# A change to a kernel

A Trainium2 kernel in Tile. Each change is traced through the code before it is run; then its result is given, and at the end why.

## The inputs

From the reference program:

~~~python
D_MODEL = 2048
BATCH = 1
SEQ = 256
DEPTH = 1
EPS = 1e-6
GLA_HEADS = 8
GLA_DV = D_MODEL // 2 // GLA_HEADS
GLA_DK = GLA_DV // 2
GLA_GATE_RANK = 16
GLA_GATE_NORMALIZER = 16.0
GLA_CHUNK = 64
MOBA_HEADS = 8
MOBA_HEAD_DIM = D_MODEL // 2 // MOBA_HEADS
MOBA_BLOCK = 256
MOBA_TOPK = 3
MOBA_QCHUNK = 32
ROPE_THETA = 500000.0
ROPE_DIMS = MOBA_HEAD_DIM // 4
PEER_HEADS = 8
PEER_N_KEYS = 128
PEER_N_EXPERTS = PEER_N_KEYS * PEER_N_KEYS
PEER_QUERY_DIM = 256
PEER_TOPK = 16
PEER_TOKEN_CHUNK = 128
IN_SPLITS = (GLA_HEADS * GLA_DK, GLA_HEADS * GLA_DK, GLA_HEADS * GLA_DV, GLA_HEADS * GLA_DV, GLA_GATE_RANK,
             MOBA_HEADS * MOBA_HEAD_DIM, MOBA_HEADS * MOBA_HEAD_DIM, MOBA_HEADS * MOBA_HEAD_DIM)
IN_WIDTH = sum(IN_SPLITS)
MIX_WIDTH = GLA_HEADS * GLA_DV + MOBA_HEADS * MOBA_HEAD_DIM
kernel_name = "hybrid_gla_moba_peer_adaln"
_drawn_inputs = setup_inputs
def setup_inputs(seed: int = 0) -> dict:
    key = jax.random.key(seed)
    ks = jax.random.split(key, 16)
    D = D_MODEL
    nrm = lambda k, shape, s: jax.random.normal(k, shape, jnp.float32) * s
    return {
        "x": nrm(ks[0], (BATCH, SEQ, D), 1.0),
        "c": nrm(ks[1], (BATCH, D), 1.0),
        "positions": jnp.broadcast_to(jnp.arange(SEQ, dtype=jnp.int32)[None, :], (BATCH, SEQ)),
        "w_ada": nrm(ks[2], (D, 6 * D), 0.5 * D ** -0.5),
        "b_ada": nrm(ks[3], (6 * D,), 0.01),
        "norm1_g": 1.0 + nrm(ks[4], (D,), 0.02),
        "w_in": nrm(ks[5], (D, IN_WIDTH), D ** -0.5),
        "gla_w_a2": nrm(ks[6], (GLA_GATE_RANK, GLA_HEADS * GLA_DK), GLA_GATE_RANK ** -0.5),
        "gla_b_a": nrm(ks[7], (GLA_HEADS * GLA_DK,), 0.1),
        "gla_norm_g": 1.0 + nrm(ks[8], (GLA_DV,), 0.02),
        "moba_q_norm_g": 1.0 + nrm(ks[9], (MOBA_HEAD_DIM,), 0.02),
        "moba_k_norm_g": 1.0 + nrm(ks[10], (MOBA_HEAD_DIM,), 0.02),
        "w_out": nrm(ks[11], (MIX_WIDTH, D), MIX_WIDTH ** -0.5),
        "norm2_g": 1.0 + nrm(ks[12], (D,), 0.02),
        "peer_w_q": nrm(ks[13], (D, PEER_HEADS * PEER_QUERY_DIM), D ** -0.5),
        "peer_sub_keys": nrm(ks[14], (PEER_HEADS, 2, PEER_N_KEYS, PEER_QUERY_DIM // 2), (PEER_QUERY_DIM // 2) ** -0.5),
        "peer_u": nrm(jax.random.fold_in(ks[15], 0), (PEER_N_EXPERTS, D), D ** -0.5),
        "peer_v": nrm(jax.random.fold_in(ks[15], 1), (PEER_N_EXPERTS, D), 1.0),
    }
def setup_inputs(seed=0):
    import zlib
    import numpy as np
    out = dict(_drawn_inputs(seed))
    spreads = {}
    factors = {'norm1_g': 3.979,
     'gla_b_a': 3.576,
     'gla_norm_g': 16.518,
     'moba_q_norm_g': 23.573,
     'moba_k_norm_g': 8.0,
     'norm2_g': 8.0}
    for name, (base, spread) in spreads.items():
        noise = np.random.default_rng([zlib.crc32(name.encode()), seed]).standard_normal(out[name].shape)
        drawn = base * np.exp(spread * noise) if base else spread * noise
        out[name] = __import__('jax').numpy.asarray(drawn.astype(out[name].dtype))
    for name, factor in factors.items():
        out[name] = (out[name] * factor).astype(out[name].dtype)
    return out
~~~

## The kernel

This version passes the check below. Parts that the changes do not touch are left out, as marked.

~~~python
import math
from contextlib import ExitStack
import numpy as np
import concourse.bass as bass
import concourse.tile as tile
from concourse import mybir
from concourse._compat import with_exitstack
F32 = mybir.dt.float32
F32R = mybir.dt.float32r
F16 = mybir.dt.float16
I32 = mybir.dt.int32
U32 = mybir.dt.uint32
AF = mybir.ActivationFunctionType
OP = mybir.AluOpType
AX = mybir.AxisListType
PSUM = bass.MemoryType.PSUM
D = 2048
T = 256
KB = D // 128
EPS = 1e-6
NJ = 128
GROUPS = ((0, 16), (16, 24))
DENSE = 40
HEAD = 4
AHEAD = 16
EARLY = 4
ATLAST = 1
ROOM = 8
IDLE = 1
START = 2
SPLITS = 3
LOADS = 7
EARLYX = 4
WFIRST = 5
WMORE = 2
ON_V = (121,)
ANGLES = 12
SMALL = 2
FIRST_COLS = ((0, 2), (16, 2), (2, 2), (18, 2))
FIRSTS = (7, 20, 41, 54)
ROPES = (65, 66, 69, 73)
ATTENDS = (76, 79, 79, 83, 85, 86)
GLA = 90
SILU = 98
GATE = 104
RESID = 111
LEAD = -30
SLOPE = 20
MORE = 42
GATE_SCALE = 4096.0
NEG = -3.0e38
MASKED = -1.0e30
def _pieces(value, bits, n):
    out, rest = [], value
    for _ in range(n - 1):
        e = math.floor(math.log2(abs(rest)))
        step = 2.0 ** (e - bits + 1)
        p = math.trunc(rest / step) * step
        out.append(p)
        rest -= p
    out.append(float(np.float32(rest)))
    return out
@with_exitstack
def hybrid_layer(ctx, tc, x, c, pos, w_ada0, w_ada, w_gate, b_cols, n1g, w_in, w_ga, wa2, ba, gla_g, q_g, k_g,
                 w_out, n2g, w_q, keys, u, v, out, dbg=None):
    nc = tc.nc
    V, S, G, P = nc.vector, nc.scalar, nc.gpsimd, nc.tensor
    consts = ctx.enter_context(tc.tile_pool(name="consts", bufs=1))
    hTp = ctx.enter_context(tc.tile_pool(name="hTp", bufs=4))
    dram = ctx.enter_context(tc.tile_pool(name="dram", bufs=1, space=bass.MemoryType.DRAM))
    ctx.enter_context(tc.manual_schedule(engines={mybir.EngineType.SP}))
    def dump(name, ap):
        if dbg and name in dbg:
            nc.sync.dma_start(out=dbg[name], in_=ap)
    def const(shape, dtype, name):
        return consts.tile(shape, dtype, name=name)
    ccol = const([128, KB], F32, "ccol")
    jp = const([128, 128], F32, "jp")
    G.iota(jp, pattern=[[1, 128]], base=0, channel_multiplier=-1, allow_small_or_imprecise_dtypes=True)
    ident = const([128, 128], F32, "ident")
    V.tensor_scalar(ident, jp, 0.0, None, op0=OP.is_equal)
# ... lines 82 to 84 left out
    G.iota(io128, pattern=[[1, 128]], base=0, channel_multiplier=0, allow_small_or_imprecise_dtypes=True)
    io16 = const([128, 16], F32, "io16")
    G.iota(io16, pattern=[[1, 16]], base=0, channel_multiplier=0, allow_small_or_imprecise_dtypes=True)
    nhalf = const([128, 16], F32, "nhalf")
    V.memset(nhalf, -0.5)
    bcol = const([128, 96], F32, "bcol")
    ncol = const([128, 2, KB], F32, "ncol")
    mod = const([128, 96], F32, "mod")
    acol = const([128, 2, KB], F32, "acol")
    posi = const([128, 2], I32, "posi")
    place = const([128, 2, 128], U32, "place")
    worth = const([128, 2, 128], F32, "worth")
    spread = [dram.tile([NJ - DENSE + 1, 128, 128], F32, name=f"spread{tt}") for tt in range(2)]
    def load(src, pool, width=2048):
        raw = pool.tile([128, width], F32, name="raw")
        if len(src.shape) == 3:
            nc.sync.dma_start(out=raw.rearrange("p (b n) -> p b n", b=src.shape[1]), in_=src)
        else:
            nc.sync.dma_start(out=raw, in_=src)
        return raw
    def rstd_of(pool, ss, n, width, tag):
        r = pool.tile([128, n], F32, name=tag, tag=tag)
        G.tensor_scalar(r, ss, 1.0 / width, EPS, op0=OP.mult, op1=OP.add)
        G.tensor_tensor(r, r, nhalf[:, :n], op=OP.pow)
        return r
    clock = {"PE": 0.0}
    def pe(out, lhs, rhs, **kw):
        clock["PE"] += rhs.free_size() / 1000 * (0.422 if rhs.dtype == F32R else 0.836)
        P.matmul(out, lhs, rhs, **kw)
    def mm3(ps, lh, ll, rh, rl, start, stop):
        pe(ps, lh, rh, start=start, stop=False)
        pe(ps, lh, rl, start=False, stop=False)
        pe(ps, ll, rh, start=False, stop=stop)
    sc = const([128, KB], F32, "sc")
    def ada_step(ch, b, acc, raw):
        for k in range(2):
            kb = 2 * b + k
            w = raw[:, 512 * k:512 * (k + 1)]
            if kb == 0:
                V.tensor_scalar(acc, w, sc[:, 0:1], None, op0=OP.mult)
            else:
                V.scalar_tensor_tensor(acc, w, sc[:, kb:kb + 1], acc, op0=OP.mult, op1=OP.add)
    def ada_end(ch, acc, ps):
        with tc.high_priority():
            mod_of(4 * ch, 4, acc, ps)
    def mod_of(m, n, acc, ps):
        for k in range(n):
            pe(ps[:, k:k + 1], acc[:, 128 * k:128 * (k + 1)], ones[:, 0:1], start=True, stop=True)
        V.tensor_tensor(mod[:, m:m + n], ps[:, 0:n], bcol[:, m:m + n], op=OP.add)
    def split_hi(r, pool=None, tag="hl"):
        t = (pool or hlp).tile([128, 2, 1024], F32R, name="hl", tag=tag)
        S.activation(t[:, 0], r, AF.Copy)
        return t
    def split_lo(r, t, eng):
        eng.tensor_tensor(t[:, 1], r, t[:, 0].bitcast(F32), op=OP.subtract)
        return t
    def split(r, eng):
        return split_lo(r, split_hi(r), eng)
    def shifted(k0, n, zT, which):
        full = w4([128, n, T], "full")
        for k in range(n):
            V.tensor_scalar(full[:, k], zT[:, k], acol[:, which, k0 + k:k0 + k + 1],
                            mod[:, 48 * which + k0 + k:48 * which + k0 + k + 1], op0=OP.mult, op1=OP.add)
        return full
    def hi_of(full, t=None, k0=0, n=4):
        if t is None:
            t = hTp.tile([128, 2, 4, T], F32R, name="hT")
        S.activation(t[:, 0, k0:k0 + n], full, AF.Copy)
        return t
    def lo_of(full, t, k0=0, n=4):
        V.tensor_tensor(t[:, 1, k0:k0 + n], full, t[:, 0, k0:k0 + n].bitcast(F32), op=OP.subtract)
        return t
    def a_cols(which, k0, n=4):
        V.scalar_tensor_tensor(acol[:, which, k0:k0 + n], mod[:, 48 * which + 16 + k0:48 * which + 16 + k0 + n],
                               1.0, ncol[:, which, k0:k0 + n], op0=OP.add, op1=OP.mult)
    front = ExitStack()
    pj = ctx.enter_context(tc.tile_pool(name="pj", bufs=1))
    rawp = ctx.enter_context(tc.tile_pool(name="rawp", bufs=6))
    hlp = ctx.enter_context(tc.tile_pool(name="hl1", bufs=4))
    adap = front.enter_context(tc.tile_pool(name="adap", bufs=3))
    c1 = front.enter_context(tc.tile_pool(name="c1", bufs=1))
    wk = front.enter_context(tc.tile_pool(name="wk", bufs=2))
    psA = front.enter_context(tc.tile_pool(name="psA", bufs=2, space=PSUM))
    def w4(shape, name, dtype=F32):
        return wk.tile(shape, dtype, name=name, tag="w4", bufs=3)
    def w2(shape, name, dtype=F32):
        return wk.tile(shape, dtype, name=name, tag="w2", bufs=3)
    def mm_ps(name="mm"):
        return psA.tile([128, 512], F32, name=name, tag="mm", bufs=3)
    def tp_ps(name="tp"):
        return psA.tile([128, 512], F32, name=name, tag="tp", bufs=2)
    def at_ps(name="at"):
        return psA.tile([128, 512], F32, name=name, tag="at", bufs=2)
    def big(name, slot):
        return pj.tile([128, 2048], F32, name=name, tag=f"pj{slot}")
    EN = mybir.EngineType
    ordered = ExitStack()
    ordered.enter_context(tc.manual_schedule(engines={EN.PE, EN.DVE, EN.Activation, EN.Pool}))
    def pair_of(name):
        t = hTp.tile([128, 2, 2048], F32, name=name, tag="x2", bufs=1)
        return [t[:, 0], t[:, 1]]
    nc.sync.dma_start(out=ccol, in_=c)
    chunks = [0, 4, 1, 5, 2, 6, 3, 7, 8, 9, 10, 11, 12, 16, 13, 17, 14, 18, 15, 19]
    groups = list(FIRST_COLS) + [(4 * ch, 4) for ch in chunks[2:]]
    columns = [(g, b) for g, (_, n) in enumerate(groups) for b in range(2 * n)]
    coming, due, ada = [], [], {"loaded": 0, "done": 0}
    def ada_load():
        if ada["loaded"] < len(columns):
            g, b = columns[ada["loaded"]]
            m, n = groups[g]
            coming.append((load((w_ada0[g, b] if n == 2 else w_ada[m // 4, b]), adap, 1024), m, n, b))
            ada["loaded"] += 1
    def ada_op():
        if not coming:
            return
        raw, m, n, b = coming.pop(0)
        w, nk = 128 * n, 8 // n
        if b == 0:
            ada["acc"] = psA.tile([128, 512], F32, name="acc", tag="acc", bufs=1)
        acc = ada["acc"][:, 0:w]
        for k in range(nk):
            kb = nk * b + k
            part = raw[:, w * k:w * (k + 1)]
            if kb == 0:
                V.tensor_scalar(acc, part, sc[:, 0:1], None, op0=OP.mult)
            elif kb < KB - 1:
                V.scalar_tensor_tensor(acc, part, sc[:, kb:kb + 1], acc, op0=OP.mult, op1=OP.add)
            else:
                total = adap.tile([128, 512], F32, name="total", bufs=2)
                V.scalar_tensor_tensor(total[:, 0:w], part, sc[:, kb:kb + 1], acc, op0=OP.mult, op1=OP.add)
                due.append((m, n, total))
        ada["done"] += 1
        ada_load()
    def ada_ends():
        while due:
            m, n, total = due.pop(0)
            mod_of(m, n, total, tp_ps("ada_ps"))
    def ada_until(n):
        while ada["done"] < n:
            ada_op()
            if len(due) == 2:
                ada_ends()
        ada_ends()
# ... lines 228 to 234 left out
    raws, parts = [], []
    def w_load():
        if len(raws) < len(weights_in):
            kind, q, n, i = weights_in[len(raws)][:4]
            raws.append(load(w_in[n, q, i] if kind == "in" else w_out[q, n, i // 2, i % 2], rawp, 1024))
    def w_split(eng=G):
        if len(parts) < len(weights_in):
            parts.append(split(raws[len(parts)], eng))
# ... lines 243 to 251 left out
    cmask = c1.tile([128, 128], F32, name="cmask")
    V.tensor_scalar(cmask, jp, 0.0, MASKED, op0=OP.is_gt, op1=OP.mult)
    low = c1.tile([128, 128], F32, name="low")
    V.tensor_scalar(low, jp, 0.0, 0.0625, op0=OP.is_ge, op1=OP.mult)
    V.memset(low[0:64, 64:128], 0.0)
    upp = c1.tile([128, 128], F32, name="upp")
    V.tensor_scalar(upp, jp, 0.0, 0.0625, op0=OP.is_lt, op1=OP.mult)
    V.memset(upp[64:128, 0:64], 0.0)
    allow = c1.tile([128, 128], U32, name="allow")
    V.tensor_scalar(allow, low, 0.0, None, op0=OP.is_gt)
    chunk_of = c1.tile([128, 2], F32, name="chunk_of")
# ... lines 263 to 265 left out
    ss = [wk.tile([128, 2], F32, name="ssh") for _ in range(2)]
    for i in range(START):
        ada_op()
    for tt in range(2):
# ... lines 270 to 272 left out
    for tt in range(2):
        V.tensor_tensor(ss[tt][:, 0:1], ss[tt][:, 0:1], ss[tt][:, 1:2], op=OP.add)
        for _ in range(2 - 2 * tt):
            ada_op()
        rs.append(rstd_of(wk, ss[tt][:, 0:1], 1, D, "rs"))
    for tt in range(2):
        S.activation(xs[tt], xs[tt], AF.Copy, scale=rs[tt])
    zTt = [hTp.tile([128, 2048], F32, name=name, tag="hT") for name in ("zTa", "zTb")]
    def turn_x(p2s):
        for p2 in p2s:
            ps = tp_ps()
            for k in range(2):
                for tt in range(2):
                    kb = 2 * p2 + k
                    P.transpose(ps[:, 256 * k + 128 * tt:256 * k + 128 * (tt + 1)], xs[tt][:, 128 * kb:128 * (kb + 1)], ident)
            S.activation(zTt[p2 // 4][:, 512 * (p2 % 4):512 * (p2 % 4 + 1)], ps, AF.Copy)
            yield
    for _ in turn_x(range(EARLYX)):
# ... lines 291 to 296 left out
    def first_h(q, k0=0, n=4):
        ada_until(16 * q + 4 * (k0 + n))
        yield
        a_cols(0, 4 * q + k0, n)
        zT4 = zTt[q // 2][:, 1024 * (q % 2):1024 * (q % 2 + 1)].rearrange("p (k t) -> p k t", k=4)
        full = shifted(4 * q + k0, n, zT4[:, k0:k0 + n], 0)
        yield
        h1[q] = hi_of(full, h1[q], k0, n)
        yield
        lo_of(full, h1[q], k0, n)
    def run(gen):
        for _ in gen:
            pass
    for _ in range(WMORE):
# ... lines 311 to 314 left out
    wa2t = c1.tile([32, 512], F32, name="wa2t")
    glag = c1.tile([128, 128], F32, name="glag")
    qkg = c1.tile([128, 2, 32], F32, name="qkg")
    qkcol = c1.tile([128, 2], F32, name="qkcol")
# ... lines 319 to 323 left out
    gahl = c1.tile([128, 2, KB * 16], F32R, name="gahl")
    ga = c1.tile([128, 2, 16], F32, name="ga")
    def small_loads():
        D_ = nc.sync
# ... lines 328 to 334 left out
        for tt in range(2):
# ... lines 336 to 343 left out
    cs = c1.tile([128, 2, 2, 16], F32, name="cs")
    tabs = c1.tile([128, 2, 2, 4, 16], F32, name="tabs")
    freq = c1.tile([128, 16], F32, name="freq")
# ... lines 347 to 349 left out
    posf = c1.tile([128, 2], F32, name="posf")
    ang = c1.tile([128, 2, 2, 16], F32, name="ang")
    kk = c1.tile([128, 2, 2, 16], F32, name="kk")
    magic = 1.5 * 2.0 ** 23
    def reduce_by(a, k, period, bits, n):
        V.tensor_scalar(k, a, 1.0 / period, magic, op0=OP.mult, op1=OP.add)
        V.tensor_scalar(k, k, magic, None, op0=OP.subtract)
        for p in _pieces(period, bits, n):
            V.scalar_tensor_tensor(a, k, -p, a, op0=OP.mult, op1=OP.add)
# ... lines 359 to 378 left out
    held = {}
    def project(q, n, hf, group, part):
        first, last = (q, hf) == group[0], (q, hf) == group[-1]
        if first:
# ... lines 383 to 385 left out
        for tt in range(2):
# ... lines 387 to 416 left out
    mixm = [hTp.tile([128, 2, 4, T], F32R, name="mixm", tag="hT") for _ in range(2)]
    scale = 128.0 ** -0.5
    def rope(tt, i):
# ... lines 420 to 424 left out
        ss8 = wk.tile([128, 8], F32, name="ss8")
# ... lines 426 to 448 left out
    def attend(tt, h0):
# ... lines 450 to 461 left out
        mx = wk.tile([128, nh], F32, name="mx")
        V.tensor_reduce(mx, sm, AX.X, OP.max, negate=True)
        yield
        den = wk.tile([128, nh], F32, name="den")
# ... lines 466 to 489 left out
    gaT = c1.tile([32, T], F32, name="gaT")
    V.memset(gaT, 1.0)
    mixg = []
    def gate_silu():
        for tt in range(2):
            g2 = gg[:, 1024 * tt:1024 * (tt + 1)]
            S.activation(g2, g2, AF.Silu)
        yield
        for tt in range(2):
            g3 = gg[:, 1024 * tt:1024 * (tt + 1)].rearrange("p (h d) -> p h d", h=8)
            V.tensor_tensor(g3, g3, glag[:, None, :].to_broadcast([128, 8, 128]), op=OP.mult)
            yield
    def gla():
        pgT = tp_ps("pgT")
        for tt in range(2):
# ... lines 505 to 512 left out
        for tt in range(2):
            pe(pz[tt], gaT[0:17, 128 * tt:128 * (tt + 1)], wa2t[0:17], start=True, stop=True)
        yield
        for tt in range(2):
# ... lines 517 to 519 left out
        for tt in range(2):
# ... lines 521 to 523 left out
        for tt in range(2):
# ... lines 525 to 527 left out
        for tt in range(2):
            pe(pb[tt], low, quarter(tt, 0), start=True, stop=True)
        yield
        for tt in range(2):
# ... lines 532 to 535 left out
        for tt in range(2):
# ... lines 537 to 539 left out
        for tt in range(2):
# ... lines 541 to 543 left out
        for tt in range(2):
            S.activation(quarter(tt, 3), pu[tt], AF.Exp)
        for tt in range(2):
# ... lines 547 to 558 left out
        decs = wk.tile([128, 2, 8], F32, name="dec")
        for tt in range(2):
# ... lines 561 to 566 left out
        before = [states[0][:, 0], states[0][:, 1], states[1][:, 0], states[1][:, 1]]
        V.memset(before[0], 0.0)
        pas = []
        def scores(tt, par):
            pa = at_ps("pa")
            qdT, kdT = gTT[:, 1024 * tt:1024 * tt + 512], gTT[:, 1024 * tt + 512:1024 * (tt + 1)]
            rows = slice(64 * par, 64 * par + 64)
            for h in range(4):
                cols = slice(128 * h, 128 * (h + 1))
                pe(pa[:, cols], kdT[rows, cols], qdT[rows, cols], start=True, stop=True)
            return pa
        def masked(tt, par, pa):
            am = quarter(tt, par)
            V.memset(am, 0.0)
            V.copy_predicated(am.rearrange("p (h l) -> p h l", h=4), allow[:, None, :].to_broadcast([128, 4, 128]),
                              pa.rearrange("p (h l) -> p h l", h=4))
        def update(cc):
            tt, trow = cc // 2, slice(64 * (cc % 2), 64 * (cc % 2 + 1))
            pup = tp_ps("pup")
            for hh in range(8):
                rows = slice(64 * (hh % 2), 64 * (hh % 2) + 64)
                pe(pup[rows, 128 * (hh // 2):128 * (hh // 2 + 1)], quarter(tt, 3)[trow, 64 * hh:64 * (hh + 1)],
                         gv[trow, 1024 * tt + 128 * hh:1024 * tt + 128 * (hh + 1)], start=True, stop=True)
            return pup
        def updated(cc, pup):
            for hp in range(4):
                hs, dc = slice(128 * hp, 128 * (hp + 1)), 2 * hp + cc % 2
                V.scalar_tensor_tensor(before[cc + 1][:, hs], before[cc][:, hs], decs[:, cc // 2, dc:dc + 1], pup[:, hs],
                                       op0=OP.mult, op1=OP.add)
        def read(tt):
            qdT = gTT[:, 1024 * tt:1024 * tt + 512]
            po_ = [at_ps("po0"), at_ps("po1")]
            for hh in range(8):
                par, slot = hh % 2, hh // 2
                rows, ocol = slice(64 * par, 64 * par + 64), slice(128 * slot, 128 * (slot + 1))
                for cc in range(2):
                    pe(po_[par][64 * cc:64 * (cc + 1), ocol], qdT[rows, 128 * slot + 64 * cc:128 * slot + 64 * (cc + 1)],
                             before[2 * tt + cc][rows, ocol], start=True, stop=False)
                pe(po_[par][:, ocol], quarter(tt, par)[:, 128 * slot:128 * (slot + 1)],
                         gv[:, 1024 * tt + 128 * hh:1024 * tt + 128 * (hh + 1)], start=False, stop=True)
            return po_
        def taken(tt, po_):
            oo = w4([128, 8, 128], "oo")
            sq = ges[tt][:, 0:1024].rearrange("p (h d) -> p h d", h=8)
            for par in range(2):
                o3 = po_[par].rearrange("p (h d) -> p h d", h=4)
                S.activation(oo.rearrange("p (h b) d -> p b h d", b=2)[:, par], o3, AF.Copy)
                S.activation(sq.rearrange("p (h b) d -> p b h d", b=2)[:, par], o3, AF.Square)
            return oo, sq
        def normed(tt, oo, sq):
            ss8 = wk.tile([128, 8], F32, name="ss8")
# ... lines 618 to 621 left out
            yield
            V.tensor_tensor(oo, oo, r[:, :, None].to_broadcast([128, 8, 128]), op=OP.mult)
            yield
            for h4 in range(2):
# ... lines 626 to 628 left out
                p3 = ps.rearrange("p (h t) -> p h t", h=4)
                ts = slice(128 * tt, 128 * (tt + 1))
                S.activation(mixg[h4][:, 0, :, ts], p3, AF.Copy)
                V.tensor_tensor(mixg[h4][:, 1, :, ts], p3, mixg[h4][:, 0, :, ts].bitcast(F32), op=OP.subtract)
# ... lines 633 to 647 left out
        mixg.extend(hTp.tile([128, 2, 4, T], F32R, name="mixg", tag="hT") for _ in range(2))
# ... lines 649 to 671 left out
    ssx = c1.tile([128, 2, 4], F32, name="ssx")
    x2 = pair_of("x2")
    gate1 = []
    def gate_one():
        ada_until(96)
        gate1.append(big("gate1", 3))
        for q in range(4):
            dg = w2([128, 512], "dg")
            for k in range(4):
                V.tensor_scalar(dg[:, 128 * k:128 * (k + 1)], ident, mod[:, 32 + 4 * q + k:33 + 4 * q + k], None, op0=OP.mult)
            yield
            ps = tp_ps("g1")
            pe(ps, ones, dg, start=True, stop=True)
            S.activation(gate1[0][:, 512 * q:512 * (q + 1)], ps, AF.Copy)
    def out_project(half, n, i, part):
        mix = (mixm, mixg)[half]
        ns = slice(512 * n, 512 * (n + 1))
        if i == 0:
            held["ps"] = [mm_ps(), mm_ps()]
        pss = held["ps"]
        for tt in range(2):
            for k in range(2):
                kb = 2 * i + k
                ts, cs_ = slice(128 * tt, 128 * (tt + 1)), slice(512 * k, 512 * (k + 1))
                mm3(pss[tt], mix[kb // 4][:, 0, kb % 4, ts], mix[kb // 4][:, 1, kb % 4, ts],
                    part[:, 0, cs_], part[:, 1, cs_], kb == 0, kb == 7)
        if i < 3:
            return None
        def after():
            for tt in range(2):
                t = x2[tt][:, ns]
                if half == 0:
                    S.activation(t, pss[tt], AF.Copy)
                else:
                    g = w2([128, 512], "gated")
                    V.tensor_tensor(g, pss[tt], gate1[0][:, ns], op=OP.mult)
                    V.tensor_tensor(t, t, g, op=OP.add)
                    S.activation(g, t, AF.Square, accum_out=ssx[:, tt, n:n + 1])
            if half == 1:
                active.append(turned(n))
        return after
    def residual():
        for n in range(4):
            ns = slice(512 * n, 512 * (n + 1))
            xr = [w2([128, 512], "xr") for _ in range(2)]
            for tt in range(2):
                S.dma_start(out=xr[tt], in_=x[128 * tt:128 * (tt + 1), ns])
            yield
            for tt in range(2):
                t = x2[tt][:, ns]
                V.tensor_tensor(t, t, gate1[0][:, ns], op=OP.mult)
                V.tensor_tensor(t, t, xr[tt], op=OP.add)
    z2 = []
    def turned(n):
        if n % 2 == 0:
            z2.append(big("z2", n).rearrange("p (k t) -> p k t", k=8))
        yield
        yield
        for k2 in range(2):
            ps = tp_ps()
            for k in range(2):
                for tt in range(2):
                    kb = 4 * n + 2 * k2 + k
                    P.transpose(ps[:, 256 * k + 128 * tt:256 * k + 128 * (tt + 1)], x2[tt][:, 128 * kb:128 * (kb + 1)], ident)
            k0 = 4 * (n % 2) + 2 * k2
            S.activation(z2[n // 2][:, k0:k0 + 2], ps.rearrange("p (k t) -> p k t", k=2), AF.Copy)
# ... lines 738 to 742 left out
    active, after, at = [], None, 0
    while len(parts) < SPLITS:
        w_split()
    for step, it in enumerate(items):
        ada_ends()
        if it:
            while len(raws) < min(len(weights_in), at + LOADS):
                w_load()
            w_split(V if step in ON_V else G)
            nxt = (project if it[0] == "in" else out_project)(*it[1:], parts[at])
            at += 1
        else:
            nxt = None
        while coming and 1.456 * (len(raws) + ada["loaded"]) + LEAD < clock["PE"] + (SLOPE * step + MORE * max(0, step - 58)) / 100:
            ada_op()
        if after:
            after()
        after = nxt
        active += [g for at_, g in begins if at_ == step]
        active = [g for g in active if next(g, g) is not g]
    if after:
        after()
# ... lines 765 to 770 left out
    S.dma_start(out=ktile, in_=keys)
    selt = big("sel", 5)
    rs = []
    for tt in range(2):
        ss1 = wk.tile([128, 1], F32, name="ss")
        V.tensor_reduce(ss1, ssx[:, tt], AX.X, OP.add)
        rs.append(rstd_of(wk, ss1, 1, D, "rs"))
    ada_op()
    ada_ends()
    dg = w2([128, T], "dg")
    for tt in range(2):
        V.tensor_scalar(dg[:, 128 * tt:128 * (tt + 1)], ident, rs[tt], None, op0=OP.mult)
    rows = at_ps("rows")
    pe(rows[:, 0:T], ones, dg, start=True, stop=True)
    h2 = []
    for q in range(4):
        ada_until(112 + 16 * q)
        a_cols(1, 4 * q)
        full = w4([128, 4, T], "full")
        t = hTp.tile([128, 2, 4, T], F32R, name="hT")
        for k in range(4):
            kb = 4 * q + k
            V.scalar_tensor_tensor(full[:, k], z2[kb // 8][:, kb % 8], acol[:, 1, kb:kb + 1], rows[:, 0:T],
                                   op0=OP.mult, op1=OP.mult)
            S.activation(t[:, 0, k], full[:, k], AF.Identity, bias=mod[:, 48 + kb:49 + kb])
        for k in range(4):
            kb = 4 * q + k
            V.scalar_tensor_tensor(t[:, 1, k], full[:, k], mod[:, 48 + kb:49 + kb], t[:, 0, k].bitcast(F32),
                                   op0=OP.add, op1=OP.subtract)
        h2.append(t)
    ordered.close()
    dump("mod", mod[:, 0:80])
    if dbg:
        for tt in range(2):
            dump(f"x2_{tt}", x2[tt])
        for q in range(4):
            dump(f"h2_{q}", h2[q].bitcast(F32))
    idx = const([128, 2, T], F16, "idx")
    ghl = const([128, T, 2], F16, "ghl")
    sel = selt[:, 0:768].rearrange("p (a b c) -> p a b c", a=2, b=3)
    tv = [selt[:, 1024 + 128 * tt:1152 + 128 * tt].rearrange("p (h k) -> p h k", h=8) for tt in range(2)]
    def q_head(h, mid=None):
        qt = adap.tile([128, 2, T], F32, name="qt", tag="raw")
        order = [(cc, hf) for hf in range(2) for cc in range(2)] if h == 0 else [(cc, hf) for cc in range(2) for hf in range(2)]
        parts, pq = {}, {}
        for cc, hf in order:
            if h == 0 or hf == 0:
                for f in ((hf,) if h == 0 else range(2)):
                    parts[cc, f] = split(load(w_q[2 * h + cc, f], rawp, 1024), (G, V)[cc * f])
            if hf == 0:
                pq[cc] = mm_ps("pq")
        runs = [(cc, 4 * i) for i in range(4) for cc in range(2)] if h == 0 else [(cc, 4 * i) for cc in range(2) for i in range(4)]
        for cc, k0 in runs:
            for kb in range(k0, k0 + 4):
                pt_ = parts[cc, kb // 8]
                cs_ = slice(128 * (kb % 8), 128 * (kb % 8 + 1))
                hq = h2[kb // 4]
                mm3(pq[cc][:, 0:T], pt_[:, 0, cs_], pt_[:, 1, cs_], hq[:, 0, kb % 4], hq[:, 1, kb % 4], kb == 0, kb == KB - 1)
            if mid and (cc, k0) == (0, 4):
                mid()
            if k0 == 12:
                S.activation(qt[:, cc], pq[cc][:, 0:T], AF.Copy)
        return qt
    def top_k(h, qt, pair):
        ipos, indf = pair
        for tt in range(2):
            ps = at_ps("sps")
            for cc in range(2):
                P.matmul(ps[:, 128 * cc:128 * (cc + 1)], qt[:, cc, 128 * tt:128 * (tt + 1)],
                         ktile[:, 128 * (2 * h + cc):128 * (2 * h + cc + 1)], start=True, stop=True)
            tk = w4([128, 3, 256], "tk")
            sv = tk[:, 0].rearrange("p (c k) -> p c k", c=2)
            sr = tk[:, 1].rearrange("p (c k) -> p c k", c=2)
# ... lines 844 to 847 left out
            val = wk.tile([128, 2, 16], F32, name="val")
            ind = wk.tile([128, 2, 16], U32, name="ind")
# ... lines 850 to 856 left out
            V.tensor_scalar(cf[:, 0:16], val[:, 1], val[:, 0, 0:1], None, op0=OP.add)
            V.tensor_tensor(cf[:, 16:72].rearrange("p (a b) -> p a b", a=7), val[:, 0, 1:8, None].to_broadcast([128, 7, 8]),
                            val[:, 1:2, 0:8].to_broadcast([128, 7, 8]), op=OP.add)
            V.tensor_scalar(cf[:, 72:80], val[:, 0, 8:16], val[:, 1, 0:1], None, op0=OP.add)
            tvh = tv[tt][:, h]
# ... lines 862 to 866 left out
    def pick(h, pair):
        ipos, indf = pair
        rc = selt[:, 1664:1792].bitcast(U32).rearrange("p (a k) -> p a k", a=2)
        flat = ipos.rearrange("p t h k -> p (t h k)")
        V.tensor_scalar(rc[:, 0], flat, 3, None, op0=OP.logical_shift_right)
        V.tensor_scalar(rc[:, 1], flat, 7, None, op0=OP.bitwise_and)
        ab = selt[:, 1792:2048].rearrange("p (a k) -> p a k", a=4)
        V.tensor_copy(ab[:, 0:2], rc)
        row, col, t0, t1 = (ab[:, i] for i in range(4))
        V.scalar_tensor_tensor(t0, row, 9.0, col, op0=OP.is_ge, op1=OP.mult)
        V.tensor_scalar(t1, row, 1.0, 8.0, op0=OP.is_equal, op1=OP.mult)
        V.tensor_tensor(row, row, t0, op=OP.add)
        V.tensor_tensor(col, col, t0, op=OP.subtract)
        V.tensor_scalar(row, row, 1.0, 0.0, op0=OP.subtract, op1=OP.max)
        V.tensor_tensor(col, col, t1, op=OP.add)
        eqs = []
        for tt in range(2):
            for cc in range(2):
                eq = w2([128, 2, 16, 16], "eq")
                V.tensor_tensor(eq, ab[:, cc, 32 * tt:32 * (tt + 1)].rearrange("p (h k) -> p h k", h=2)[:, :, :, None].to_broadcast([128, 2, 16, 16]),
                                io16[:, None, None, :].to_broadcast([128, 2, 16, 16]), op=OP.is_equal)
                G.tensor_tensor(eq, eq, indf[:, tt, cc, :, None, :].to_broadcast([128, 2, 16, 16]), op=OP.mult)
                eqs.append((eq, sel[:, tt, cc, 16 * h:16 * (h + 2)].rearrange("p (h k) -> p h k", h=2)))
        return eqs
    def picked(eqs):
        for eq, o in eqs:
            V.tensor_reduce(o, eq, AX.X, OP.add)
    gels = [big(f"gel{i}", i).rearrange("p (j t) -> p j t", j=8) for i in range(2)]
    def gel_of(j):
        return gels[j % AHEAD // 8][:, j % 8]
    def u_half(j, hf):
        return split(load(u[j, :, 1024 * hf:1024 * (hf + 1)], rawp, 1024), G if j < EARLY else V)
    def u_steps(j, place, parts=None):
        pa = place("pa")
        for kb in range(KB):
            if kb % 8 == 0:
                part = parts[kb // 8] if parts else u_half(j, kb // 8)
            cs_ = slice(128 * (kb % 8), 128 * (kb % 8 + 1))
            hq = h2[kb // 4]
            mm3(pa[:, 0:T], part[:, 0, cs_], part[:, 1, cs_], hq[:, 0, kb % 4], hq[:, 1, kb % 4], kb == 0, kb == KB - 1)
            if kb == KB - 1:
                S.activation(gel_of(j), pa[:, 0:T], AF.Gelu)
            if kb % 2:
                yield
    def u_block(j, place, parts=None):
        for _ in u_steps(j, place, parts):
            pass
    kept = dram.tile([2, 128, 2048], F32, name="kept")
    zeros = w4([128, 1024], "zeros")
    G.memset(zeros, 0.0)
    blank = []
    for tt in range(2):
        flat = spread[tt].rearrange("j i t -> (j i t)").rearrange("(p r n) -> p r n", p=128, n=712)
        blank += [(flat[:, 4 * r:4 * r + 4], zeros[:, None, 0:712].to_broadcast([128, 4, 712])) for r in range(4)]
    def blank_out(n):
        for _ in range(n):
            if blank:
                o, i = blank.pop(0)
                nc.sync.dma_start(out=o, in_=i)
    ctx.enter_context(tc.manual_schedule(engines={mybir.EngineType.PE}))
    qts, pair, eqs = {0: q_head(0)}, None, []
    def rank(h):
        nonlocal pair, eqs
        if h % 2 == 0:
            b0 = 1280 + 192 * (h // 2 % 2)
            pair = (selt[:, b0:b0 + 64].bitcast(U32).rearrange("p (t h k) -> p t h k", t=2, h=2),
                    selt[:, b0 + 64:b0 + 192].rearrange("p (t c h k) -> p t c h k", t=2, c=2, h=2))
        top_k(h, qts.pop(h), pair)
        picked(eqs)
        eqs = pick(h - 1, pair) if h % 2 else []
    for h in range(8):
        early = h < min(ROOM, 7)
        blank_out(2)
        if h < 7:
            qts[h + 1] = q_head(h + 1, (lambda: rank(h)) if early else None)
        else:
            for j in range(ATLAST):
                u_block(j, mm_ps)
        if h == 1:
            for tt in range(2):
                nc.sync.dma_start(out=kept[tt], in_=x2[tt])
        if not early:
            rank(h)
    picked(eqs)
    for j in range(ATLAST, EARLY):
        u_block(j, mm_ps)
    for tt in range(2):
        ex = wk.tile([128, 8, 16], F32, name="ex")
        V.tensor_tensor(ex, tv[tt], tv[tt][:, :, 0:1].to_broadcast([128, 8, 16]), op=OP.subtract)
        S.activation(ex, ex, AF.Exp)
        den = wk.tile([128, 8], F32, name="ss8")
        V.tensor_reduce(den, ex, AX.X, OP.add)
        V.reciprocal(den, den)
        V.tensor_tensor(sel[:, tt, 2].rearrange("p (h k) -> p h k", h=8), ex,
                        den[:, :, None].to_broadcast([128, 8, 16]), op=OP.mult)
        jm = wk.tile([128, 128], F32, name="jm")
        G.tensor_scalar(jm, sel[:, tt, 1], float(DENSE - 1), 0.0, op0=OP.subtract, op1=OP.max)
        ip = wk.tile([128, 128], F32, name="ip")
        G.tensor_scalar(ip, sel[:, tt, 0], 128.0, jp[:, 0:1], op0=OP.mult, op1=OP.subtract)
        V.scalar_tensor_tensor(place[:, tt], jm, 16384.0, ip, op0=OP.mult, op1=OP.add)
        G.tensor_copy(worth[:, tt], sel[:, tt, 2])
        ps = tp_ps("selT")
        for i in range(3):
            P.transpose(ps[:, 128 * i:128 * (i + 1)], sel[:, tt, i], ident)
        ts = slice(128 * tt, 128 * (tt + 1))
        V.tensor_copy(idx[:, :, ts], ps[:, 0:256].rearrange("p (c t) -> p c t", c=2))
        V.tensor_scalar(ghl[:, ts, 0], ps[:, 256:384], GATE_SCALE, None, op0=OP.mult)
# ... lines 974 to 977 left out
    gp = ctx.enter_context(tc.tile_pool(name="gp", bufs=1, reuse_waits="tile"))
    dk = ctx.enter_context(tc.tile_pool(name="dk", bufs=2, reuse_waits="tile"))
    psU = ctx.enter_context(tc.tile_pool(name="psU", bufs=1, space=PSUM, reuse_waits="tile"))
    own = [(0, 0), (1, 0), (1, 1), (2, 0), (3, 0), (3, 1)]
    banks = ["out%d%d" % o for o in own[:2]] + ["A", "rot"] + ["out%d%d" % o for o in own[2:]]
    def bank(tag, name=None, shape=(128, 512)):
        return psU.tile(list(shape), F32, name=name or tag, tag=tag)
    group_of = [n for n, (_, nj) in enumerate(GROUPS) for _ in range(nj)]
    gates = {}
    def gates_of(n):
        if n not in gates:
            if n % 2:
                gates[n] = [(0, 16, hTp.tile([128, 16, T], F32, name="G", tag="x2", bufs=1)),
                            (16, 8, pj.tile([128, 8, T], F32, name="G", tag="pj5"))]
            else:
                gates[n] = [(0, 24, gp.tile([128, 24, T], F32, name="G", tag="G"))]
        return gates[n]
    def gate_of(j):
        n = group_of[j]
        k = j - GROUPS[n][0]
        return next(t[:, k - k0] for k0, nk, t in gates_of(n) if k0 <= k < k0 + nk)
    def g_hot(n, t0, nt):
        j0, nj = GROUPS[n]
        eqj = dk.tile([128, nt, nj], F16, name="eqj")
        V.tensor_tensor(eqj, io128[:, None, j0:j0 + nj].to_broadcast([128, nt, nj]),
                        idx[:, 1, t0:t0 + nt, None].to_broadcast([128, nt, nj]), op=OP.is_equal)
        p2 = dk.tile([128, nt, 2, nj], F16, name="p2")
        V.tensor_tensor(p2, eqj[:, :, None, :].to_broadcast([128, nt, 2, nj]),
                        ghl[:, t0:t0 + nt, :, None].to_broadcast([128, nt, 2, nj]), op=OP.mult)
        p1 = []
        for t8 in range(nt // 8):
            p1.append(dk.tile([128, 8, 128], F16, name="p1"))
            V.tensor_tensor(p1[-1], io128[:, None, :].to_broadcast([128, 8, 128]),
                            idx[:, 0, t0 + 8 * t8:t0 + 8 * (t8 + 1), None].to_broadcast([128, 8, 128]), op=OP.is_equal)
        return n, t0, nt, p1, p2
    def g_mm(hot, tag):
        n, t0, nt, p1, p2 = hot
        pg = bank(tag, "pg", (128, nt, 2, GROUPS[n][1]))
        for t in range(nt):
            P.matmul(pg[:, t].rearrange("p s j -> p (s j)"), p1[t // 8][:, t % 8], p2[:, t].rearrange("p s j -> p (s j)"),
                     start=True, stop=True)
        return n, t0, nt, pg
    def g_sum(n, t0, nt, pg):
        for k0, nk, t in gates_of(n):
            nk = min(nk, GROUPS[n][1] - k0)
            if nk > 0:
                V.tensor_reduce(t[:, 0:nk, t0:t0 + nt], pg[:, :, :, k0:k0 + nk].rearrange("p t s j -> p j t s"), AX.X, OP.add)
    for h in range(8):
        for tt in range(2):
            flat = spread[tt].rearrange("j i (t o) -> (j i t) o", o=1)
            for k in range(16 * h, 16 * (h + 1)):
                G.indirect_dma_start(flat, bass.IndirectOffsetOnAxis(ap=place[:, tt, k:k + 1], axis=0), worth[:, tt, k:k + 1], None,
                                     compute_op=OP.add)
    for t in banks:
        bank(t)
    gates_of(0)
    def rest():
        for j in range(EARLY, AHEAD - 1):
            yield from u_steps(j, lambda name: bank(("A", "out30")[j % 2], name))
    steps, total, done = rest(), 8 * (AHEAD - 1 - EARLY), 0
    for ch in range(16):
        g_sum(*g_mm(g_hot(0, 16 * ch, 16), ("rot", "out31")[ch % 2]))
        while done < total * (ch + 1) // 16:
            next(steps)
            done += 1
    parts, wts, pending, dense = {}, {}, None, {}
    def gate_load(j):
        if DENSE <= j < NJ:
            dense[j] = dk.tile([128, T], F32, name="gt", bufs=4)
            for tt in range(2):
                nc.sync.dma_start(out=dense[j][:, 128 * tt:128 * (tt + 1)], in_=spread[tt][j - DENSE + 1])
    def v_hi(j, hf):
        raw = load(v[j, :, 1024 * hf:1024 * (hf + 1)], rawp, 1024)
        parts[j, hf] = split_hi(raw, *((pj, f"pj{2 + (2 * j + hf) % 3}") if j < NJ - 1 else ()))
        return raw
    def weights(j, raw):
        wf = dk.tile([128, T], F32, name="wf")
        if j < DENSE:
            V.scalar_tensor_tensor(wf, gel_of(j), 1.0 / GATE_SCALE, gate_of(j), op0=OP.mult, op1=OP.mult)
        else:
            V.tensor_tensor(wf, gel_of(j), dense.pop(j), op=OP.mult)
        wt = dk.tile([128, 2, T], F32R, name="wt")
        S.activation(wt[:, 0], wf, AF.Copy)
        split_lo(raw, parts[j, 0], V)
        V.tensor_tensor(wt[:, 1], wf, wt[:, 0].bitcast(F32), op=OP.subtract)
        wts[j] = wt
    calls = {}
    for n in range(1, len(GROUPS)):
        nt = 8 if GROUPS[n][1] > 16 else 16
        todo = [(n, t0, nt) for t0 in range(0, T, nt)]
        steps = list(range(GROUPS[n - 1][0], GROUPS[n][0] - 1))
        if n == 1:
            todo = todo[HEAD:]
        for i, step in enumerate(steps):
            calls[step] = todo[len(todo) * i // len(steps):len(todo) * (i + 1) // len(steps)]
            assert len(calls[step]) <= 2
    light = [j for j in range(14, NJ - 20) if len(calls.get(j, ())) < 2]
    ada_at = {light[i * len(light) // 32]: i for i in range(32)}
    def pieces(step):
        c = calls.get(step, [])
        return [(lambda a=a: g_hot(*a)) for a in c] + [None] * (2 - len(c))
# ... lines 1079 to 1081 left out
    for o in own:
        pout[o] = bank("out%d%d" % o)
    order = [(0, 1), (0, 0), (1, 0), (2, 1), (1, 1), (2, 0), (3, 0), (3, 1)]
    accs = dk.tile([128, 1024], F32, name="accs", bufs=1)
    for o in order:
        if o not in pout:
            acc[o] = accs[:, 512 * len(acc):512 * (len(acc) + 1)]
    first, second = pieces(0)
    pending, later = g_mm(first(), "rot"), second and second()
    ctx.enter_context(tc.manual_schedule(engines={mybir.EngineType.DVE, mybir.EngineType.Activation}))
    ups = {}
    def u_prep(j):
        if j < NJ:
            ups[j] = [u_half(j, hf) for hf in range(2)]
    u_prep(AHEAD - 1)
    weights(0, v_hi(0, 0))
    for j in range(NJ - 1):
        gate_load(j + 3)
        raws = [v_hi(j, 1)]
        u_prep(j + AHEAD)
        if j + 2 < NJ:
            raws.append(v_hi(j + 1, 0))
        if j + AHEAD - 1 < NJ:
            u_block(j + AHEAD - 1, lambda name: bank("A", name), ups.pop(j + AHEAD - 1))
        first, second = pieces(j + 1)
        if pending:
            g_sum(*pending)
            pending = None
        if j - 1 in ada_at and ada_at[j - 1] % 8 == 7:
            ada_end(20 + ada_at[j - 1] // 8, ada["acc"], bank("rot", "ada_ps"))
        q = j - (NJ - 14)
        if j == NJ - 16:
            last = gp.tile([128, 3, 2048], F32, name="back", tag="G")
            back, gate2 = [last[:, 0], last[:, 1]], last[:, 2]
            for tt in range(2):
                nc.sync.dma_start(out=back[tt], in_=kept[tt])
        if 0 <= q < 4:
            dg = dk.tile([128, 512], F32, name="ada_acc", bufs=1)
            for k in range(4):
                V.tensor_scalar(dg[:, 128 * k:128 * (k + 1)], ident, mod[:, 80 + 4 * q + k:81 + 4 * q + k], None, op0=OP.mult)
            ps = bank("A", "g2")
            P.matmul(ps, ones, dg, start=True, stop=True)
            S.activation(gate2[:, 512 * q:512 * (q + 1)], ps, AF.Copy)
        split_lo(raws[0], parts[j, 1], V)
        hot = first and first()
        wt = wts.pop(j)
        for i, (n, tt) in enumerate(order):
            js = [(j, wt)] if j < NJ - 2 else [(j, wt), (j + 1, wts[j + 1])]
            if (n, tt) in pout:
                ps, st, sp = pout[n, tt], j == 0, j == NJ - 2
            else:
                ps, st, sp = bank("rot"), True, True
            rs, ts = slice(512 * (n % 2), 512 * (n % 2 + 1)), slice(128 * tt, 128 * (tt + 1))
            for j_, w_ in js:
                pt_ = parts[j_, n // 2]
                mm3(ps, w_[:, 0, ts], w_[:, 1, ts], pt_[:, 0, rs], pt_[:, 1, rs], st and j_ == j, sp and j_ == js[-1][0])
            if (n, tt) in acc:
                if j == 0:
                    V.tensor_copy(acc[n, tt], ps)
                else:
                    V.tensor_tensor(acc[n, tt], acc[n, tt], ps, op=OP.add)
            if j == NJ - 2:
                ns = slice(512 * n, 512 * (n + 1))
                if i % 4 == 0:
                    fin = big("fin", i // 4)
                f = fin[:, 512 * (i % 4):512 * (i % 4 + 1)]
                V.tensor_tensor(f, acc[n, tt] if (n, tt) in acc else ps, gate2[:, ns], op=OP.mult)
                (G, V)[i % 2].tensor_tensor(f, f, back[tt][:, ns], op=OP.add)
                nc.sync.dma_start(out=out[128 * tt:128 * (tt + 1), ns], in_=f)
            if i == 1 and later:
                later = g_mm(later, "A")
            if i == 1 and j + 2 < NJ and not later:
                weights(j + 1, raws[1])
            if i == 3 and later:
                g_sum(*later)
                weights(j + 1, raws[1])
        later = None
        if hot:
            pending = g_mm(hot, "rot")
        later = second and second()
        if j == NJ - 3:
            raws = [v_hi(NJ - 1, hf) for hf in range(2)]
            weights(NJ - 1, raws[0])
            split_lo(raws[1], parts[NJ - 1, 1], V)
        if j in ada_at:
            n, b = divmod(ada_at[j], 8)
            if b == 0:
                ada["acc"] = dk.tile([128, 512], F32, name="ada_acc", bufs=1)
            ada_step(n, b, ada["acc"], load(w_gate[n, b], rawp, 1024))
def layout(inputs):
# ... lines 1172 to 1174 left out
    w_in = a["w_in"]
    main = np.concatenate([w_in[:, 3088:6160], w_in[:, 0:3072]], axis=1)
    return {
        "x": cc(a["x"].reshape(T, D)),
        "c": cc(a["c"].reshape(128, KB)),
        "pos": cc(a["positions"].reshape(2, 128).T),
        "w_ada0": cc(np.stack([a["w_ada"][:, 128 * m:128 * (m + n)].reshape(128, 4, 4, 256).transpose(1, 0, 2, 3)
# ... lines 1182 to 1186 left out
        "w_in": cc(main.reshape(4, 2, 2, 128, 12, 512).transpose(4, 0, 1, 3, 2, 5)).reshape(12, 4, 2, 128, 1024),
        "w_ga": cc(w_in[:, 3072:3088].reshape(KB, 128, 16).transpose(1, 0, 2)).reshape(128, KB * 16),
        "wa2": cc(a["gla_w_a2"]),
        "ba": cc(a["gla_b_a"].reshape(1, 512)),
# ... lines 1191 to 1196 left out
        "keys": cc(a["peer_sub_keys"].reshape(16, 128, 128).transpose(2, 0, 1)).reshape(128, 2048),
        "u": cc(a["peer_u"].reshape(128, 128, KB, 128).transpose(1, 3, 2, 0)).reshape(128, 128, 2048),
        "v": cc(a["peer_v"].reshape(128, 128, D).transpose(1, 0, 2)),
    }
def kernel(**inputs):
    import concourse.bacc as _bacc
    from concourse.bass_utils import run_bass_kernel_spmd as _run
    nc = _bacc.Bacc("TRN2", target_bir_lowering=False, num_devices=1)
    arrays, args = {}, []
    for name, a in layout(inputs).items():
        arrays[f"in_{name}_dram"] = a
        args.append(nc.dram_tensor(f"in_{name}_dram", a.shape, mybir.dt.from_np(a.dtype), kind="ExternalInput").ap())
    args.append(nc.dram_tensor("out_0_dram", (T, D), F32, kind="ExternalOutput").ap())
# ... lines 1210 to 1214 left out
~~~

## The check

Each version is built for the chip and then run in the instruction-level simulator with its race detector on. The run must end, and the outputs must be finite and agree with the reference within bounds. A version can fail by a data race, a semaphore race, a deadlock, NaN or inf, wrong values, a read of memory that it has not written, or a refusal by the build. The simulator fills memory that was never written with NaN and refuses most reads of bytes that still belong to an earlier tile. Tile gives a tile its slot at its first write; tiles of one tag take their slots in the order in which the code first writes them, while other ready work may be reordered; a deadlock over slots is found when the kernel is built.

## Change 1, to the kernel above

~~~diff
--- before.py
+++ after.py
@@ -19,8 +19,8 @@
 KB = D // 128
 EPS = 1e-6
 NJ = 128
-GROUPS = ((0, 16), (16, 24))
-DENSE = 40
+GROUPS = ((0, 16), (16, 24), (40, 24))
+DENSE = 64
 HEAD = 4
 AHEAD = 16
 EARLY = 4
@@ -805,6 +805,16 @@
             dump(f"x2_{tt}", x2[tt])
         for q in range(4):
             dump(f"h2_{q}", h2[q].bitcast(F32))
+    zeros = w4([128, 1024], "zeros")
+    G.memset(zeros, 0.0)
+    blank = []
+    for tt in range(2):
+        flat = spread[tt].rearrange("j i t -> (j i t)").rearrange("(p r n) -> p r n", p=128, n=832)
+        blank += [(flat[:, r], zeros[:, 0:832]) for r in range(10)]
+    def blank_out():
+        if blank:
+            o, i = blank.pop(0)
+            nc.sync.dma_start(out=o, in_=i)
     idx = const([128, 2, T], F16, "idx")
     ghl = const([128, T, 2], F16, "ghl")
     sel = selt[:, 0:768].rearrange("p (a b c) -> p a b c", a=2, b=3)
@@ -816,6 +826,8 @@
         for cc, hf in order:
             if h == 0 or hf == 0:
                 for f in ((hf,) if h == 0 else range(2)):
+                    if h > 0:
+                        blank_out()
                     parts[cc, f] = split(load(w_q[2 * h + cc, f], rawp, 1024), (G, V)[cc * f])
             if hf == 0:
                 pq[cc] = mm_ps("pq")
@@ -911,18 +923,22 @@
     def u_block(j, place, parts=None):
         for _ in u_steps(j, place, parts):
             pass
+    def u_wide(j, pa, parts):
+        for kb in range(KB):
+            part, cs_ = parts[kb // 8], slice(128 * (kb % 8), 128 * (kb % 8 + 1))
+            hq = h2[kb // 4]
+            if kb == KB - 1:
+                pe(pa[:, 0:T], part[:, 1, cs_], hq[:, 0, kb % 4], start=False, stop=False)
+            pe(pa.rearrange("p (s t) -> p s t", s=2), part[:, 0, cs_], hq[:, :, kb % 4], start=kb == 0, stop=kb == KB - 1)
+            if kb < KB - 1:
+                pe(pa[:, 0:T], part[:, 1, cs_], hq[:, 0, kb % 4], start=False, stop=False)
+        def add():
+            both = dk.tile([128, T], F32, name="both", bufs=1)
+            V.tensor_copy(both, pa[:, 0:T])
+            V.tensor_tensor(both, both, pa[:, T:2 * T], op=OP.add)
+            S.activation(gel_of(j), both, AF.Gelu)
+        return add
     kept = dram.tile([2, 128, 2048], F32, name="kept")
-    zeros = w4([128, 1024], "zeros")
-    G.memset(zeros, 0.0)
-    blank = []
-    for tt in range(2):
-        flat = spread[tt].rearrange("j i t -> (j i t)").rearrange("(p r n) -> p r n", p=128, n=712)
-        blank += [(flat[:, 4 * r:4 * r + 4], zeros[:, None, 0:712].to_broadcast([128, 4, 712])) for r in range(4)]
-    def blank_out(n):
-        for _ in range(n):
-            if blank:
-                o, i = blank.pop(0)
-                nc.sync.dma_start(out=o, in_=i)
     ctx.enter_context(tc.manual_schedule(engines={mybir.EngineType.PE}))
     qts, pair, eqs = {0: q_head(0)}, None, []
     def rank(h):
@@ -936,7 +952,6 @@
         eqs = pick(h - 1, pair) if h % 2 else []
     for h in range(8):
         early = h < min(ROOM, 7)
-        blank_out(2)
         if h < 7:
             qts[h + 1] = q_head(h + 1, (lambda: rank(h)) if early else None)
         else:
@@ -1022,12 +1037,11 @@
             nk = min(nk, GROUPS[n][1] - k0)
             if nk > 0:
                 V.tensor_reduce(t[:, 0:nk, t0:t0 + nt], pg[:, :, :, k0:k0 + nk].rearrange("p t s j -> p j t s"), AX.X, OP.add)
-    for h in range(8):
+    for k in range(128):
         for tt in range(2):
             flat = spread[tt].rearrange("j i (t o) -> (j i t) o", o=1)
-            for k in range(16 * h, 16 * (h + 1)):
-                G.indirect_dma_start(flat, bass.IndirectOffsetOnAxis(ap=place[:, tt, k:k + 1], axis=0), worth[:, tt, k:k + 1], None,
-                                     compute_op=OP.add)
+            G.indirect_dma_start(flat, bass.IndirectOffsetOnAxis(ap=place[:, tt, k:k + 1], axis=0), worth[:, tt, k:k + 1], None,
+                                 compute_op=OP.add)
     for t in banks:
         bank(t)
     gates_of(0)
@@ -1040,12 +1054,13 @@
         while done < total * (ch + 1) // 16:
             next(steps)
             done += 1
-    parts, wts, pending, dense = {}, {}, None, {}
+    parts, wts, pending, ring = {}, {}, None, []
     def gate_load(j):
         if DENSE <= j < NJ:
-            dense[j] = dk.tile([128, T], F32, name="gt", bufs=4)
+            if not ring:
+                ring.append(hTp.tile([128, 16, T], F32, name="ring", tag="x2", bufs=1))
             for tt in range(2):
-                nc.sync.dma_start(out=dense[j][:, 128 * tt:128 * (tt + 1)], in_=spread[tt][j - DENSE + 1])
+                nc.sync.dma_start(out=ring[0][:, j % 16, 128 * tt:128 * (tt + 1)], in_=spread[tt][j - DENSE + 1])
     def v_hi(j, hf):
         raw = load(v[j, :, 1024 * hf:1024 * (hf + 1)], rawp, 1024)
         parts[j, hf] = split_hi(raw, *((pj, f"pj{2 + (2 * j + hf) % 3}") if j < NJ - 1 else ()))
@@ -1055,7 +1070,7 @@
         if j < DENSE:
             V.scalar_tensor_tensor(wf, gel_of(j), 1.0 / GATE_SCALE, gate_of(j), op0=OP.mult, op1=OP.mult)
         else:
-            V.tensor_tensor(wf, gel_of(j), dense.pop(j), op=OP.mult)
+            V.tensor_tensor(wf, gel_of(j), ring[0][:, j % 16], op=OP.mult)
         wt = dk.tile([128, 2, T], F32R, name="wt")
         S.activation(wt[:, 0], wf, AF.Copy)
         split_lo(raw, parts[j, 0], V)
@@ -1096,12 +1111,15 @@
     u_prep(AHEAD - 1)
     weights(0, v_hi(0, 0))
     for j in range(NJ - 1):
-        gate_load(j + 3)
+        gate_load(j + 4)
         raws = [v_hi(j, 1)]
         u_prep(j + AHEAD)
         if j + 2 < NJ:
             raws.append(v_hi(j + 1, 0))
-        if j + AHEAD - 1 < NJ:
+        added = None
+        if j + AHEAD - 1 < NJ and j >= GROUPS[-1][0]:
+            added = u_wide(j + AHEAD - 1, bank("A"), ups.pop(j + AHEAD - 1))
+        elif j + AHEAD - 1 < NJ:
             u_block(j + AHEAD - 1, lambda name: bank("A", name), ups.pop(j + AHEAD - 1))
         first, second = pieces(j + 1)
         if pending:
@@ -1123,6 +1141,8 @@
             P.matmul(ps, ones, dg, start=True, stop=True)
             S.activation(gate2[:, 512 * q:512 * (q + 1)], ps, AF.Copy)
         split_lo(raws[0], parts[j, 1], V)
+        if added:
+            added()
         hot = first and first()
         wt = wts.pop(j)
         for i, (n, tt) in enumerate(order):
~~~

### Trace

1. The diff in order.
   - `GROUPS` gains (40, 24) and `DENSE` becomes 64, so `spread` becomes [65, 128, 128].
   - `zeros`, `blank` and `blank_out` move up. Each tensor is now cleared in 10 pieces of 832, one piece per call in `q_head` for h > 0.
   - `u_wide` is added: bank "A", plus a `dk` tile `both`.
   - The old blanking and `blank_out(2)` go.
   - The scatter loop alternates tt inside k.
   - The `gt` tiles (bufs=4) give way to one `ring` tile under tag "x2", index j % 16, loaded four steps ahead.
   - The main loop uses `u_wide` from j = 40, with `added()` after `split_lo(raws[0], ...)`.

2. Is `spread` fully cleared? 65·128·128 = 1,064,960 elements = 128·8320, and 8320 = 10·832. `flat[:, r]` is [128, 832], as is `zeros[:, 0:832]`. There are 20 pieces. `q_head` reaches `blank_out()` when hf == 0, for 2 values of cc and 2 of f: four calls a head. Heads 1 to 7 give 28 calls, and the list is empty after head 5. All clears precede the scatters in code, on tracked DRAM tiles. Closed by the count.

3. Does `zeros` starve tag "w4" (3 slots)? It is first written by `G.memset` after the four `full` tiles, as before, and is 4 KiB like them. It is held until the clears in `q_head(5)`, while `tk` tiles pass through the other two slots. The former version held it until h = 7 across the same `tk` tiles, so the hold is shorter now. The first clear sits on SP after the `q_head(0)` loads. It waits for the memset, which needs only a finished `full`, whose loads on SP come earlier. No cycle.

4. Are scatter indices right? `jm` is max(j - 63, 0): j = 64 gives row 1, j = 127 gives row 64 (the last), and j < 64 gives the spare row 0. The reader takes `spread[tt][j - DENSE + 1]`, so j = 64 reads row 1 and j = 127 row 64. Within one DMA every partition adds its own t, so no index repeats. The Trainium skill (DMA: Bandwidth & Descriptors) warns that accumulating DMAs on the same bytes need a completion wait. Each scatter names all of `flat`, so each overlaps the preceding one on the same tt in Tile's access history and gets that wait. The other tt is another DRAM tile. Alternation removes no needed order.

5. Group 2 gates. `gates_of(2)` takes the even branch: [128, 24, T] under tag "G", 24 KiB, one slot. Group 0 is last read by `weights(15)`, at j = 14. Group 2 steps are 16 to 38, 23 steps with 32 pieces of nt = 8, at most 2 each, so the assertion holds. `calls[16]` has one piece: `hot` at j = 15, `g_mm` at the end of 15, `g_sum` at j = 16, after `weights(15)`. The last, `calls[38]`, is built at j = 37 and summed at j = 38, by i == 3 at the latest. `weights(40)` runs at j = 39. The bank needs 8·2·24 = 384 words. Every t of 0 to 255 is covered, since only n == 1 drops HEAD pieces. `back` takes tag "G" at j = 112, after `weights(63)` at j = 62.

6. `light` and `ada_at`. Of steps 14 to 107, step 14 has 2 calls (todo 26:28), and 9 of 16 to 38 have two, leaving 84. 84 over 32 gives distinct steps, the last at index 81, step 105, so its end is at j = 106, before `mod` 80 to 95 is read at j = 114. Can `ada_end` collide with `pending` on "rot"? In iteration j, `g_sum(*pending)` comes first, then `ada_end`. The PE matmul would wait for that sum. `ada_acc`, one slot, is rewritten by `ada_step` only at the end of the iteration, after `ada_end` has been written in code. Closed.

7. Ring. `gate_load(j + 4)` makes the tile at j = 60 for expert 64, slot 0. The earlier "x2" tile holds gates for 16 to 31, last read by `weights(31)` at j = 30. Size 16·256·4 = 16 KiB, equal to the others of that tag. `weights(64)` runs at j = 63. At j = 76, expert 80 goes into slot 0, whose last read was at 63: a tracked WAR within the tile. Expert 127 is loaded at j = 123, slot 15; `weights(127)` runs at j = 125. Both 128-column halves are written, so no column is unwritten. The first load also waits for all scatters, which wait on nothing from this loop.

8. `u_wide` arithmetic. `hq[:, :, kb % 4]` is [128, 2, 256] and the output is [128, 2, 256]: 512 fp32, one bank, and 512 moving columns, both within the limit. Columns 0:256 get hi·hi and 256:512 get hi·lo. The narrow matmul adds lo·hi to 0:256. Their sum equals `mm3`'s three products. Flags: at kb = 0 the wide one comes first with start, clearing and overwriting the whole bank, then the narrow one accumulates. kb = 7 has both without flags. At kb = 15 the narrow one comes first and the wide one carries stop over all columns. The Trainium skill (PSUM) says a start clears bits over the whole bank and later matmuls add where bits are set. Only one start occurs, so no partial sum is lost.

9. `add()` operands. `tensor_copy` reads PSUM into `both`. The add has one PSUM input and one SBUF input, legal under the skill's limit of one PSUM tensor. Output is 4-byte SBUF. `dk` is bound before j = 40 calls it. `both` costs 1 KiB where `gt` freed 4 KiB.

10. Is "A" taken again before `added()` reads it? Other users in the iteration are `g2`, at j = 114 to 117, and, after `added()`, `later` at i == 1. `u_wide` needs j + 15 < 128, so j ≤ 112; `later` is empty once pieces end at step 38. No overlap. `ada_end` uses "rot".

11. In-order queues. DVE at `added()` waits for PE's `u_wide`, which waits for parts split in the preceding iteration and for the previous `added()`. ScalarE's Gelu waits for `both`, earlier on DVE than the `weights` that need ScalarE. DVE's next `both` waits for the previous Gelu. No loop. Gelu for j + 15 lands in slot (j - 1) % 16, last read by `weights(j - 1)` at j - 2. At j = 40 that is expert 55, first read at j = 54.

12. Unprinted: lines 1079 to 1081 hold the HEAD pieces and `pout`; the diff leaves them alone, and no printed line uses `dense` any more.

13. Forecast: no fault found. The riskiest access is the narrow accumulation inside the wide group, closed by `start=kb == 0` on the wide matmul alone; next is the ring slot reuse, closed by the 12-step distance and tracking. A builder objection to the strided two-part moving operand is the remaining risk.

Verdict before the run: it passes the check (chance of passing: 86 in 100).

### Result

The version passed the check. It also gave the right result on a Trainium2 chip.

## Why change 1 passed

A near version failed with a data race:

~~~text
RaceCondition: Single-core race (core 0)
READ(spread0_85) without proper synchronization with prior op WRITE(spread0_85) that updates DMASW0_49 to 16, but this READ only waited on DMASW0_49 >= 0. Both are SDMA packets (numbered per (queue, engine) ring, over the whole run, in the order their producers registered them): prior is packet #0 on SWDGE queue 0 (qPoolDynamic) engine 6; current is packet #1 on SWDGE queue 0 (qPoolDynamic) engine 6: same ring (engine 6), but no packet from #0 up to (not including) #1 carries DMB, and a bit on the later packet itself orders nothing before it. Remedy: DMB on the earlier packet (or one between t [cut]
[cut]
~~~

From that version to this one (the hunks that bear on the fault; 9 others are left out):

~~~diff
--- before.py
+++ after.py
@@ -1023,12 +1038,9 @@
             if nk > 0:
                 V.tensor_reduce(t[:, 0:nk, t0:t0 + nt], pg[:, :, :, k0:k0 + nk].rearrange("p t s j -> p j t s"), AX.X, OP.add)
-    for h in range(8):
+    for k in range(128):
         for tt in range(2):
             flat = spread[tt].rearrange("j i (t o) -> (j i t) o", o=1)
-            for k in range(16 * h, 16 * (h + 1)):
-                nd = G.indirect_dma_start(flat, bass.IndirectOffsetOnAxis(ap=place[:, tt, k:k + 1], axis=0), worth[:, tt, k:k + 1], None,
-                                     compute_op=OP.add).ins
-                tc.add_to_no_dep_group(f"s{h}{tt}", nd)
-                tc.declare_no_dep(nd, group=f"s{h}{tt}", reason="one head's places differ")
+            G.indirect_dma_start(flat, bass.IndirectOffsetOnAxis(ap=place[:, tt, k:k + 1], axis=0), worth[:, tt, k:k + 1], None,
+                                 compute_op=OP.add)
     for t in banks:
         bank(t)
~~~

The place most easily broken is the repeated accumulation into `spread[tt]`. All 256 scatters (128 values of k, two tensors) carry `compute_op=OP.add`, so each reads its destination and writes it later. The places can coincide: every pick with j below 64 goes to row 0 through the `max` in `jm`, so even two picks of one head with equal i meet there, and picks of different heads can name one expert. The Trainium skill (DMA: Bandwidth & Descriptors) states that nothing holds such bytes and that the earlier DMA's semaphore must be waited for.

The near version put one head's scatters in a group with `tc.declare_no_dep(nd, group=f"s{h}{tt}", ...)`. Its message shows a READ of `spread0_85` that waited only for `DMASW0_49 >= 0` while the prior WRITE raises it to 16; both are packets on one SWDGE ring with no DMB between. They are likely two scatters of one group. The message does not print the addresses.

Here the plain `G.indirect_dma_start(flat, ...)` keeps Tile's tracked dependency, so each scatter waits for the preceding one on its tensor. Alternating tt puts a scatter of the other tensor between them. The remaining risks close too: 20 clears against 28 calls, one `start` per bank in `u_wide`, and ring slots reused only after their read.

The trace in hindsight. Step 4 decided it: tracked overlap on `flat` orders the accumulates.

Step 3 is false in "The former version held it until h = 7" and "so the hold is shorter now". The old list had 8 pieces and `blank_out(2)` emptied it at h = 3; the new one empties in `q_head(5)`, called at h = 4, and is allocated earlier, so the hold is longer.

Step 13 is false in "the 12-step distance": slot 0 is read at j = 63 and reloaded at j = 76, 13 steps.

Step 12's account of the left-out lines rested on a guess. The pass settles the doubt about the two-part moving operand and the slot doubt on tag "w4".

To carry over. When accumulating indirect DMAs into one DRAM tensor are regrouped or reordered, check that each still waits for the preceding one on that tensor, and test any claim that places differ against the clamp that sends many picks to one spare row.
